# A change to a kernel

A Trainium2 kernel in Tile for eight cores. Each change is traced through the code before it is run; then its result is given, and at the end why.

## The inputs

From the reference program:

~~~python
D_MODEL = 1024
BATCH = 1
SEQ = 512
DEPTH = 1
PLE_DIM = 256
ROPE_THETA = 500000.0
EPS = 1e-6
NEG_INF = -1e30
MIX_WIDTH = D_MODEL
MLA_V_DIM = 64
MLA_NOPE_DIM = 64
MLA_ROPE_DIM = 32
MLA_QK_DIM = MLA_NOPE_DIM + MLA_ROPE_DIM
MLA_WIDTH = MIX_WIDTH // 2
MLA_HEADS = MLA_WIDTH // MLA_V_DIM
MLA_Q_RANK = 3 * D_MODEL // 8
MLA_KV_RANK = 4 * MLA_V_DIM
Q_BLOCK = 128
DIL_HEAD_DIM = 64
DIL_WIDTH = MIX_WIDTH - MLA_WIDTH
DIL_HEADS = DIL_WIDTH // DIL_HEAD_DIM
DIL_ROT_DIM = DIL_HEAD_DIM // 4
DIL_PATTERNS = ((128, 1), (512, 4), (2048, 16))
IN_SPLITS = (MLA_Q_RANK, MLA_KV_RANK, MLA_ROPE_DIM, DIL_WIDTH, DIL_WIDTH, DIL_WIDTH)
IN_WIDTH = sum(IN_SPLITS)
PEER_KEYS = 128
PEER_EXPERTS = PEER_KEYS * PEER_KEYS
PEER_HEADS = 8
PEER_QDIM = 128
PEER_HALF = PEER_QDIM // 2
PEER_TOPK = 16
PEER_CHUNK = 128
kernel_name = "hybrid_mla_dilswa_peer_encoder"
_first_inputs = setup_float32
_narrow_inputs = setup_float32
~~~

The reference program's inputs, by name, type and shape, before any split over the cores:

~~~text
x: bfloat16 [1, 512, 1024]
p: bfloat16 [1, 1, 512, 256]
g_mix: bfloat16 [1, 1024]
w_in: bfloat16 [1, 1024, 2208]
g_cq: bfloat16 [1, 384]
w_uq: bfloat16 [1, 384, 768]
g_ckv: bfloat16 [1, 256]
w_ukv: bfloat16 [1, 256, 1024]
g_out_mla: bfloat16 [1, 512]
g_out_dil: bfloat16 [1, 512]
w_out: bfloat16 [1, 1024, 1024]
g_ffn: bfloat16 [1, 1024]
w_peer_q: bfloat16 [1, 1024, 1024]
peer_keys1: bfloat16 [1, 128, 64]
peer_keys2: bfloat16 [1, 128, 64]
peer_u: bfloat16 [1, 16384, 1024]
peer_v: bfloat16 [1, 16384, 1024]
g_ple: bfloat16 [1, 1024]
w_ple_gate: bfloat16 [1, 1024, 1024]
w_ple_proj: bfloat16 [1, 256, 1024]
g_final: bfloat16 [1024]
~~~

## The kernel

This version passes the check below. Parts that the changes do not touch are left out, as marked.

~~~python
import numpy as np
import ml_dtypes
import concourse.bass as bass
from concourse import mybir
BF = mybir.dt.bfloat16
HF = mybir.dt.float16
F32 = mybir.dt.float32
I32 = mybir.dt.int32
ACT = mybir.ActivationFunctionType
ALU = mybir.AluOpType
AX = mybir.AxisListType
EPS = 1e-6
ALL = ("core_a", "core_b", "hbm")
GROUPS = [list(range(8))]
NEG = -30000.0
def input_shard_spec():
    return {
# ... lines 18 to 20 left out
        "w_peer_q": (None, None, ALL),
# ... lines 22 to 25 left out
def _mult(d):
    d = np.abs(d)
    c = (d <= 64).astype(np.float32)
    c += ((d % 4 == 0) & (d <= 256)).astype(np.float32)
    c += (d % 16 == 0).astype(np.float32)
    return c
def _rope_t(seq, rot):
    inv = 500000.0 ** (-np.arange(0, rot, 2, dtype=np.float32) / rot)
    ang = (np.arange(seq, dtype=np.float32)[:, None] * inv[None, :].astype(np.float32)).T
    c, s = np.cos(ang), np.sin(ang)
    return np.concatenate([c, c], 0), np.concatenate([-s, s], 0)
def kernel(tc, ins, outs):
    nc = tc.nc
    out = outs[0]
    bf = ml_dtypes.bfloat16
    pidx = np.arange(128)
    def pack(parts):
        cols, offs, o = [], {}, 0
        for nm, a in parts:
            a = np.ascontiguousarray(a).view(np.uint16).reshape(128, -1)
            cols.append(a)
            offs[nm] = (o, o + a.shape[1])
            o += a.shape[1]
        return np.concatenate(cols, 1).view(bf), offs, o
    pm = np.zeros((128, 96), np.float16)
    pd = np.zeros((128, 128), np.float16)
    for j in range(32):
        pm[64 + (j + 16) % 32, 64 + j] = 1
# ... lines 54 to 60 stand in the diff
    cm, sm = _rope_t(512, 32)
    cd, sd = _rope_t(512, 16)
    qs = 96.0 ** -0.5
# ... lines 64 to 72 stand in the diff
    NCAND = code.size
    sel = (pidx[:, None] % 16 == np.arange(16)[None, :]).astype(bf)
    cc_, offc, ncol = pack([("code", np.tile(code.astype(np.int32), (128, 1))),
                            ("sel", sel)])
    cc_d = nc.inline_tensor(cc_, name="c_c")
    ropeo = np.stack([np.concatenate([cm[:, 64 * c:64 * c + 64], sm[:, 64 * c:64 * c + 64]], 1) for c in range(8)])
    ropeo_d = nc.inline_tensor(ropeo.astype(np.float32), name="c_ro")
    x, w_in, out_t = ins["x"], ins["w_in"], out
    order = {mybir.EngineType.PE, mybir.EngineType.Activation, mybir.EngineType.DVE}
    with (tc.sbuf_pool(name="cst", bufs=1) as cp, tc.psum_pool(name="psum", bufs=1) as pp,
          tc.manual_schedule(engines=order)):
        nc.scalar.preload_act_table_set("natural_log_exp_and_others")
        SYNC = mybir.DependencyInfo(mybir.DependencyClass.Sync, mybir.DependencyReason.SCHED_ONLY)
        def ps(shape, dt, tag, name):
            return pp.tile(shape, dt, tag=tag, bufs={"mm": 4, "tr": 2, "u": 2}[tag], name=name)
        uT = cp.tile([128, 16, 8, 128], BF, name="uT")
        vsb = cp.tile([128, 16, 1024], BF, name="vsb")
        wq = cp.tile([128, 8, 128], BF, name="wq")
        wpl = cp.tile([128, 8, 1024], BF, name="wpl")
        cat = cp.tile([128, na], BF, name="cat")
        cct = cp.tile([128, ncol], BF, name="cct")
        gmix = cp.tile([128, 8], F32, name="gmix")
        gcol = cp.tile([128, 37], F32, name="gcol")
        hT = cp.tile([128, 8, 64], F32, name="hT")
        xnT = cp.tile([128, 8, 64], HF, name="xnT")
        pproj = cp.tile([128, 8, 64], F32, name="pproj")
        halves = cp.tile([128, 128], BF, name="halves")
        ones = cp.tile([128, 128], BF, name="ones")
        iotaM = cp.tile([128, 128, 16], BF, name="iotaM")
        iotai = cp.tile([128, 128], I32, name="iotai")
        iotar = cp.tile([128, 16, 16], BF, name="iotar")
        epst = cp.tile([128, 4], F32, name="epst")
        one = cp.tile([128, 1], F32, name="one")
        nc.vector.memset(one[:], 1.0)
        EPSC = {1024: 0, 384: 1, 256: 2, 512: 3}
        for n, c in EPSC.items():
            nc.vector.memset(epst[:, c:c + 1], n * EPS)
        def a_(nm, dt=BF):
            o0, o1 = offa[nm]
            return cat[:, o0:o1].bitcast(dt) if dt != BF else cat[:, o0:o1]
        def c_(nm, dt=BF):
            o0, o1 = offc[nm]
            return cct[:, o0:o1].bitcast(dt) if dt != BF else cct[:, o0:o1]
        def stat_r(dst, parts, n, ssp, nm):
            for i, (lh, a) in enumerate(parts):
                nc.tensor.matmul(ssp, lhsT=lh, rhs=a, start=(i == 0), stop=(i == len(parts) - 1))
            nc.scalar.activation(dst, ssp, ACT.Ln, bias=epst[:, EPSC[n]:EPSC[n] + 1])
            nc.scalar.activation(dst, dst, ACT.Exp, scale=-0.5)
        def bc(ap, k):
            return ap.unsqueeze(1).broadcast_to([128, k, ap.shape[-1]])
        def gb(cols, t):
            return cols.unsqueeze(2).broadcast_to([128, cols.shape[-1], t])
        with tc.sbuf_pool(name="front", bufs=1) as fp:
            xo = fp.tile([64, 1024], BF, name="xo")
# ... lines 127 to 132 stand in the diff
                out=wc[:, 2 * q:2 * q + 2, :],
                in_=w_in[0, 256 * q:256 * q + 256, 0:672].rearrange("(k p) c -> p k c", p=128)) for q in range(4)]
            pid = nc.scalar.partition_id()
# ... lines 136 to 144 left out
            bg = []
            def bload(o, i):
                d = nc.sync.dma_start(out=o, in_=i)
                if len(bg) >= 4:
                    tc.add_manual_dep(d.ins, bg[-4].ins.name, SYNC, reason="few loads in flight")
                bg.append(d)
# ... lines 151 to 159 stand in the diff
            nc.gpsimd.memset(dcs[0:64, 0, :], 0.125)
            nc.gpsimd.memset(dcs[64:128, 0, :], 1.0)
# ... lines 162 to 169 stand in the diff
            nc.vector.memset(wur[:, :, 0:64], 0.0)
            wukv = fp.tile([128, 2, 128], BF, name="wukv")
            bload(wukv[:], ins["w_ukv"][0, :, :].rearrange("(k p) c -> p k c", p=128))
            nc.sync.dma_start(out=rms[64:96, :, :].rearrange("p a c -> p (a c)"), in_=rm_d[:, :])
            gload(grow[24:32, 0:64], "g_out_mla", 64)
            gload(grow[24:32, 64:128], "g_out_dil", 64)
            gload(grow[0:8, :], "g_ffn", 128)
# ... lines 177 to 207 stand in the diff
            nc.vector.memset(halves[:], 0.0)
            nc.vector.memset(halves[0:64, 0:64], 1.0)
            nc.vector.memset(halves[64:128, 64:128], 1.0)
            dum = fp.tile([128, 512], BF, name="dum")
            nc.gpsimd.memset(dum[:], 0.0)
            def warm(n):
                w = ps([128, 512], F32, "u", f"warm{len(warmed)}")
                warmed.append(w)
                for _ in range(n):
                    nc.tensor.matmul(w[:], lhsT=ones[:], rhs=dum[:], start=True, stop=True)
            warmed = []
            csend = fp.tile([128, 6, 64], HF, name="csend")
            nc.vector.memset(csend[:, 5, :], 0.0)
            vd = fp.tile([128, 4, 128], HF, name="vd")
            nc.vector.memset(vd[:, :, 0:64], 1.0)
            vm = fp.tile([128, 4, 128], HF, name="vm")
            nc.vector.memset(vm[:, :, 64:128], 1.0)
# ... lines 225 to 230 stand in the diff
            sq = fp.tile([128, 8, 64], BF, tag="sq", bufs=2, name="sq0")
            xraw = fp.tile([128, 8, 64], BF, name="xraw")
            nc.vector.tensor_copy(xraw[:], tp[:])
            nc.vector.tensor_tensor(sq[:], xraw[:], xraw[:], ALU.mult)
            xg = fp.tile([128, 8, 64], F32, tag="xg", bufs=2, name="xg0")
            nc.vector.tensor_tensor(xg[:], xraw[:], gb(gmix[:], 64), ALU.mult)
            r0 = fp.tile([128, 64], F32, name="r0")
            ssp = ps([128, 64], F32, "u", "ss0")
            stat_r(r0[:], [(ones[:], sq[:, k, :]) for k in range(8)], 1024, ssp[:], "0")
            xoT = fp.tile([128, 8, 64], HF, name="xoT")
            xodone = nc.vector.tensor_tensor(xoT[:], xg[:], bc(r0[:], 8), ALU.mult)
            for d in wcl[2:]:
                tc.add_manual_dep(d.ins, xodone.ins.name, SYNC, reason="behind the broadcast of x")
            X0 = cp.tile([128, 8, 8, 64], HF, name="X0", tag="XT")
            with tc.collective(replica_groups=GROUPS, shared_outs=[X0[:]], sems=1, stream="x") as cc:
                inc = cc.remote_dma_broadcast_einops(
                    X0[:], xoT[:], remote_sem=cc.sems[0], repeat="R p k f -> S p k R f")
                cc.wait_inc(cc.sems[0], inc, acquire=[X0[:]])
            warm(10)
            nc.gpsimd.iota(iotaM[:], pattern=[[1, 128], [0, 16]], base=0, channel_multiplier=0,
                           allow_small_or_imprecise_dtypes=True)
# ... lines 252 to 262 stand in the diff
            def head(masked, nm):
                hd = Head()
                hd.masked, hd.nm = masked, nm
                hd.PT = fp.tile([128, 4, 4, 128], HF, name="PT" + nm)
                hd.P, hd.d = {}, {}
                return hd
            def score(hd, i):
                S = ps([128, 512], F32, "mm", f"S{hd.nm}{i}")
                nc.tensor.matmul(S[:], lhsT=hd.q[:, 128 * i:128 * i + 128], rhs=hd.k[:, :], start=True,
                                 stop=not hd.masked)
# ... lines 273 to 278 stand in the diff
                if hd.masked:
                    nc.scalar.activation(P[:], S[:], ACT.Exp, bias=m[:])
                else:
                    d = fp.tile([128, 1], F32, tag="d", name=f"d{hd.nm}{i}", bufs=4)
                    nc.scalar.activation(P[:], S[:], ACT.Exp, bias=m[:], accum_out=d[:])
                    hd.d[i] = d
                hd.P[i] = P
            def scale(hd, i):
                d, P = hd.d[i], hd.P[i]
                nc.vector.reciprocal(d[:], d[:])
                nc.vector.tensor_scalar(P[:], P[:], d[:], None, ALU.mult)
            def turn(hd, i):
                pt = ps([128, 4, 128], HF, "tr", f"pt{hd.nm}{i}")
                for kt in range(4):
                    nc.tensor.transpose(pt[:, 3 - kt, :], hd.P[i][:, 128 * kt:128 * kt + 128], identh)
                if hd.masked:
                    nc.vector.tensor_tensor(
                        hd.PT[:, :, i, :], pt[:],
                        t1[:, 128 * i:128 * i + 512].rearrange("p (a b) -> p a b", a=4), ALU.mult)
# ... lines 298 to 304 stand in the diff
                                     start=(kt == 0), stop=(kt == 3))
            def denom(hd, osl, dsl):
                hd.rec = fp.tile([128, 512], F32, name="rec" + hd.nm, tag="r" + hd.nm)
                nc.scalar.activation(hd.rec[osl, :], hd.O[dsl, :], ACT.Ln)
                nc.scalar.activation(hd.rec[osl, :], hd.rec[osl, :], ACT.Exp, scale=-1.0)
            def settle(hd, osl):
                nc.vector.tensor_tensor(osend[osl, :], hd.O[osl, :], hd.rec[osl, :], ALU.mult)
# ... lines 312 to 318 stand in the diff
                    nc.vector.tensor_scalar(uT[:, e, :, :].bitcast(I32), tpu[:].bitcast(I32), 0, None, ALU.bitwise_or)
            D, M = head(True, "d"), head(False, "m")
            D.v, M.v = vd, vm
            qkp = ps([128, 512], F32, "mm", "qkp")
# ... lines 323 to 325 left out
            qks = fp.tile([128, 512], HF, name="qks")
            nc.scalar.copy(qks[:], qkp[:])
            vps = ps([128, 4, 64], F32, "mm", "vdps")
            def vproj(i):
                for k in range(8):
                    nc.tensor.matmul(vps[:, i, :], lhsT=X0[:, k, 2 * i:2 * i + 2, :].rearrange("p a b -> p (a b)"),
                                     rhs=wd[:, k, 128:192], start=(k == 0), stop=(k == 7))
            vproj(0)
            qkr = ps([128, 512], F32, "mm", "qkr")
            nc.tensor.matmul(qkr[:], lhsT=a_("pd", HF), rhs=qks[:], start=True, stop=True)
            ra = fp.tile([128, 512], HF, tag="ra", name="ra_d")
            rb = fp.tile([128, 512], HF, tag="rb", name="rb_d")
            nc.vector.tensor_tensor(ra[:], qks[:], dcs[:, 0, :], ALU.mult)
            nc.vector.tensor_tensor(rb[:], qkr[:], dcs[:, 1, :], ALU.mult)
            D.q = fp.tile([64, 512], HF, name="qdT")
# ... lines 341 to 349 stand in the diff
                    if c < 5:
                        nc.tensor.matmul(ct[:, c, :], lhsT=wc[:, k, 128 * c:128 * c + 128], rhs=xoT[:, k, :],
                                         start=(k == 0), stop=(k == 7))
# ... lines 353 to 355 left out
            def mla_qk():
                qmp = ps([96, 512], F32, "mm", "qmp")
                qmr = ps([96, 512], F32, "mm", "qmr")
                for w, o in ((wuq, qmp), (wur, qmr)):
                    for k in range(3):
                        nc.tensor.matmul(o[:], lhsT=w[:, k, :], rhs=C[:, k, :, :].rearrange("p a b -> p (a b)"),
                                         start=(k == 0), stop=(k == 2))
                M.q = fp.tile([96, 512], HF, name="qmT")
                M.k = fp.tile([96, 512], HF, name="kmT")
                nc.scalar.mul(M.q[0:64, :], qmp[0:64, :], 96.0 ** -0.5)
                ram = fp.tile([128, 512], F32, name="ra_m", tag="rm")
                rbm = fp.tile([128, 512], F32, name="rb_m", tag="rd")
                nc.vector.tensor_tensor(ram[64:96, :], qmp[64:96, :], rms[64:96, 0, :], ALU.mult)
                nc.vector.tensor_tensor(rbm[64:96, :], qmr[64:96, :], rms[64:96, 1, :], ALU.mult)
                kps = ps([64, 512], F32, "mm", "kps")
                for k in range(2):
                    nc.tensor.matmul(kps[:], lhsT=wukv[:, k, 0:64],
                                     rhs=C[:, 3 + k, :, :].rearrange("p a b -> p (a b)"), start=(k == 0), stop=(k == 1))
                nc.vector.tensor_copy(M.k[64:96, :].rearrange("p (a b) -> p a b", a=8), C[64:96, 5, :, :])
                nc.scalar.copy(M.k[0:64, :], kps[:])
                nc.vector.tensor_tensor(M.q[64:96, :], ram[64:96, :], rbm[64:96, :], ALU.add)
            def mla_v():
                vpm = ps([128, 4, 64], F32, "mm", "vmps")
# ... lines 379 to 383 left out
                nc.scalar.copy(vm[:, :, 0:64], vpm[:])
            sqc = fp.tile([128, 5, 64], BF, name="sqc")
            nc.scalar.activation(sqc[:], ct[:, 0:5, :], ACT.Square)
# ... lines 387 to 450 stand in the diff
                    orecv[:], osend[:].rearrange("p (s f) -> p s f", s=8), remote_sem=cc.sems[0],
                    rearrange="R p S f -> S p R f")
                cc.wait_inc(cc.sems[0], inc, acquire=[orecv[:]])
            gps2 = ps([128, 32], BF, "u", "gpsb")
# ... lines 455 to 466 stand in the diff
            nc.vector.tensor_tensor(og[:], orecv[:], gb(gcol[:, G_OUT:G_OUT + 8], 64), ALU.mult)
            ro = fp.tile([128, 64], F32, name="ro")
            sso = ps([128, 64], F32, "tr", "sso")
            stat_r(ro[:], [(halves[:], sqo[:, k, :]) for k in range(8)], 512, sso[:], "o")
            mx = fp.tile([128, 8, 64], HF, name="mx")
            nc.vector.tensor_tensor(mx[:], og[:], bc(ro[:], 8), ALU.mult)
            sqh = fp.tile([128, 8, 64], BF, tag="sq", bufs=2, name="sqh")
            hg = fp.tile([128, 8, 64], F32, tag="xg", bufs=2, name="hg")
            ssh = ps([128, 64], F32, "tr", "ssh")
            for n in range(2):
                ch = slice(4 * n, 4 * n + 4)
                hp = ps([128, 4, 64], F32, "mm", f"hp{n}")
# ... lines 479 to 483 left out
                nc.vector.tensor_tensor(hT[:, ch, :], hp[:], xraw[:, ch, :], ALU.add)
                nc.scalar.activation(sqh[:, ch, :], hT[:, ch, :], ACT.Square)
                nc.vector.tensor_tensor(hg[:, ch, :], hT[:, ch, :], gb(gcol[:, G_FFN + 4 * n:G_FFN + 4 * n + 4], 64),
# ... lines 487 to 498 stand in the diff
                bload(wpl[:, 2 * q:2 * q + 2, :],
# ... lines 500 to 516 stand in the diff
            def onehot(j):
                o1 = qp.tile([128, 128, 16], BF, tag="o1", name=f"o1_{j}", bufs=2)
                o2 = qp.tile([128, 128, 16], BF, tag="o2", name=f"o2_{j}", bufs=2)
                def pb(s):
                    return pix[:, s, 16 * j:16 * j + 16].unsqueeze(1).broadcast_to([128, 128, 16])
                nc.vector.tensor_tensor(o2[:], iotaM[:], pb(1), ALU.is_equal)
                nc.vector.tensor_tensor(o1[:], iotaM[:], pb(0), ALU.is_equal)
                nc.vector.tensor_tensor(o1[:], o1[:], pb(2), ALU.mult)
                oh[j] = (o1, o2)
            def gates(j):
                o1, o2 = oh[j]
                Gs = qp.tile([128, 128, 16], BF, tag="Gs", name=f"Gs{j}", bufs=2)
                for t4 in range(4):
                    gp = ps([128, 4, 128], F32, ("tr", "u")[t4 % 2], f"gp{j}{t4}")
                    for t in range(4):
                        nc.tensor.matmul(gp[:, t, :], lhsT=o2[:, :, 4 * t4 + t], rhs=o1[:, :, 4 * t4 + t],
                                         start=True, stop=True)
                    nc.scalar.copy(Gs[:, :, 4 * t4:4 * t4 + 4].rearrange("p i t -> p t i"), gp[:])
                Gr = qp.tile([128, 8, 16, 16], BF, name=f"Gr{j}")
                with tc.collective(replica_groups=GROUPS, shared_outs=[Gr[:]], sems=1, stream=f"g{j % 2}") as cc:
                    inc = cc.remote_dma_broadcast_einops(
                        Gr[:].rearrange("p r i t -> p r (i t)"), Gs[:].rearrange("p (s i) t -> p s (i t)", s=8),
                        remote_sem=cc.sems[0], rearrange="R p S f -> S p R f")
                    cc.wait_inc(cc.sems[0], inc, acquire=[Gr[:]])
                Grs[j] = Gr
            def weigh(j):
                for e2 in range(2):
                    es = slice(8 * e2, 8 * e2 + 8)
                    nc.vector.tensor_tensor(A[:, es, j, :, :], A[:, es, j, :, :],
                                            Grs[j][:, :, es, :].rearrange("p r e t -> p e r t"), ALU.mult)
            yrs = {}
            ybs = {}
            def second(j, n):
                if n == 0:
                    ybs[j] = qp.tile([128, 1024], BF, tag="yb", name=f"yb{j}", bufs=2)
                yb = ybs[j]
                yp = ps([128, 512], F32, "mm", f"yp{j}{n}")
                for e in range(16):
                    nc.tensor.matmul(yp[:], lhsT=A[:, e, j, :, :].rearrange("p r t -> p (r t)"),
                                     rhs=vsb[:, e, 512 * n:512 * n + 512], start=(e == 0), stop=(e == 15))
                nc.scalar.copy(yb[:, 512 * n:512 * n + 256], yp[:, 0:256])
# ... lines 558 to 560 left out
                yr = qp.tile([128, 1024], BF, name=f"yr{j}", tag="yr", bufs=2)
                with tc.collective(replica_groups=GROUPS, shared_outs=[yr[:]], sems=1, stream=f"y{j % 2}") as cc:
                    inc = cc.remote_dma_broadcast_einops(
                        yr[:], yb[:], remote_sem=cc.sems[0], rearrange="R (S a) f -> S (R a) f")
                    cc.wait_inc(cc.sems[0], inc, acquire=[yr[:]])
# ... lines 566 to 569 left out
            def collect(j):
                js = slice(16 * j, 16 * j + 16)
                yr = yrs[j]
                yt = ps([128, 8, 16], F32, "u", f"yt{j}")
                for c in range(8):
                    nc.tensor.matmul(yt[:, c, :], lhsT=yr[:, 128 * c:128 * c + 128], rhs=c_("sel"), start=True, stop=True)
                nc.vector.tensor_tensor(hT[:, :, js], yt[:], hT[:, :, js], ALU.add)
                nc.vector.tensor_tensor(sqy[:, :, js], hT[:, :, js], hT[:, :, js], ALU.mult)
                nc.vector.tensor_tensor(hgy[:, :, js], hT[:, :, js], gb(gcol[:, G_PLE:G_PLE + 8], 16), ALU.mult)
            def finish_(j):
                js = slice(16 * j, 16 * j + 16)
# ... lines 581 to 588 stand in the diff
            nc.tensor.transpose(tpkk[:], kk[:], ident)
# ... lines 590 to 600 stand in the diff
                for bb in range(2):
                    b = 2 * b2 + bb
                    nc.tensor.matmul(sps[:, bb, :], lhsT=qsb[:, 128 * b:128 * b + 128], rhs=kblk[:],
# ... lines 604 to 608 left out
            for e in range(1, 7):
                first(e)
            vv = qp.tile([128, 4, 2, 16], F32, name="vv")
            for b in range(4):
                for s in range(2):
                    src = senc[:, b, 128 * s:128 * s + 128]
                    t2 = qp.tile([128, 128], F32, tag="t2", name=f"t2_{b}{s}", bufs=2)
# ... lines 616 to 623 left out
            idr = qp.tile([128, 8, 16, 16], BF, name="idr", tag="Gs", bufs=2)
            nc.scalar.copy(idr[:].rearrange("p a r k -> p (a r) k"),
# ... lines 626 to 628 left out
            for a, n1, n2 in blocks:
                nc.vector.tensor_tensor(
                    cand[:, :, o:o + n1 * n2].rearrange("p b (r c) -> p b r c", r=n1),
                    vv[:, :, 0, a:a + n1].unsqueeze(3).broadcast_to([128, 4, n1, n2]),
                    vv[:, :, 1, 0:n2].unsqueeze(2).broadcast_to([128, 4, n1, n2]), ALU.add)
# ... lines 634 to 651 left out
            eq = qp.tile([128, 8, 16, 16], BF, name="eq", tag="Gs", bufs=2)
            nc.vector.tensor_tensor(
                eq[:], rkb[:].rearrange("p s (b k) -> p (s b) k", b=4).unsqueeze(2).broadcast_to([128, 8, 16, 16]),
                iotar[:].unsqueeze(1).broadcast_to([128, 8, 16, 16]), ALU.is_equal)
            nc.vector.tensor_tensor(eq[:], eq[:], idr[:], ALU.mult)
            val = qp.tile([128, 3, 64], BF, name="val")
            for w in (8, 4, 2):
                nc.vector.tensor_tensor(eq[:, :, 0:w, :], eq[:, :, 0:w, :], eq[:, :, w:2 * w, :], ALU.add)
            nc.vector.tensor_tensor(val[:, 0:2, :].rearrange("p s (b k) -> p (s b) k", b=4), eq[:, :, 0, :],
                                    eq[:, :, 1, :], ALU.add)
            nc.scalar.activation(ge[:], ge[:], ACT.Exp)
            gs = qp.tile([128, 4], F32, name="gs")
            nc.vector.tensor_reduce(gs[:], ge[:], AX.X, ALU.add)
            nc.vector.reciprocal(gs[:], gs[:])
            nc.vector.tensor_tensor(val[:, 2, :].rearrange("p (b k) -> p b k", b=4), ge[:],
                                    gs[:].unsqueeze(2).broadcast_to([128, 4, 16]), ALU.mult)
            first(7)
            first(8)
            first(9)
            vt = [ps([16, 2 - q, 512], BF, ("tr", "u")[q], f"vt{q}") for q in range(2)]
            for b in range(4):
                for q in range(3):
                    nc.tensor.transpose(vt[q // 2][:, q % 2, 128 * b:128 * b + 128], val[:, q, 16 * b:16 * b + 16], ident)
# ... lines 675 to 678 left out
            pix = qp.tile([128, 3, 64], BF, name="pix")
            with tc.collective(replica_groups=GROUPS, shared_outs=[pix[:]], sems=1, stream="o") as cc:
                inc = cc.remote_dma_broadcast_einops(
# ... lines 682 to 699 stand in the diff
            onehot(1)
            first(13)
            gates(0)
            onehot(2)
# ... lines 704 to 716 stand in the diff
            collect(0)
            second(1, 1)
# ... lines 719 to 733 left out
            for n in range(2):
                gp2 = ps([128, 4, 64], F32, "mm", f"gate{n}")
                gps_.append(gp2)
                for c in range(4):
                    d0 = 128 * (4 * n + c)
                    for k in range(8):
                        nc.tensor.matmul(gp2[:, c, :], lhsT=wpl[:, k, d0:d0 + 128], rhs=hgy[:, k, :],
                                         start=(k == 0), stop=(k == 7))
                if n == 0:
                    finish_(3)
                    nc.scalar.preload_act_table_set("gelu_and_others")
            for n in range(2):
                ch = slice(4 * n, 4 * n + 4)
                nc.vector.tensor_tensor(gt[:, ch, :], gps_[n][:], bc(ry[:], 4), ALU.mult)
                nc.scalar.activation(gt[:, ch, :], gt[:, ch, :], ACT.Tanh, scale=0.5)
# ... lines 749 to 757 left out
            tpo = [ps([64, 512], F32, "mm", f"tpo{n}") for n in range(2)]
# ... lines 759 to 766 left out
            for n in range(2):
                of = qp.tile([64, 512], BF, name=f"of{n}")
# ... lines 769 to 773 left out
                with tc.collective(replica_groups=GROUPS, shared_outs=[ofull], sems=1, stream=f"y{n}") as cc:
                    inc = cc.remote_dma_broadcast_einops(
                        ofull, of[:], remote_sem=cc.sems[0], repeat="R p f -> S p R f")
                    cc.wait_inc(cc.sems[0], inc, acquire=[ofull])
                nc.sync.dma_start(out=out_t[0, :, 512 * n:512 * n + 512].rearrange("(r p) f -> p r f", p=64),
                                  in_=ofull)
~~~

## The check

Each version is built for the chip and then run in the instruction-level simulator with its race detector on. The run must end, and the outputs must be finite and agree with the reference within bounds. A version can fail by a data race, a semaphore race, a deadlock, NaN or inf, wrong values, a read of memory that it has not written, or a refusal by the build. The simulator fills memory that was never written with NaN and refuses most reads of bytes that still belong to an earlier tile. Tile gives a tile its slot at its first write; tiles of one tag take their slots in the order in which the code first writes them, while other ready work may be reordered; a deadlock over slots is found when the kernel is built.

## Change 1, to the kernel above

~~~diff
--- before.py
+++ after.py
@@ -54,7 +54,7 @@
     for b0 in (0, 64):
         for j in range(16):
             pd[b0 + (j + 8) % 16, b0 + j] = 1
-    ca, offa, na = pack([("identh", np.eye(128, dtype=np.float16)), ("ident", np.eye(128, dtype=bf)), ("pd", pd)])
+    ca, offa, na = pack([("identh", np.eye(128, dtype=np.float16)), ("ident", np.eye(128, dtype=bf)), ("pd", pd), ("pm", pm)])
     ca_d = nc.inline_tensor(ca, name="c_a")
     dd = np.arange(7)
     tb = _mult(128 * (dd[None, :, None] - 3) + pidx[None, None, :] - pidx[:, None, None])
@@ -64,9 +64,10 @@
     rm_d = nc.inline_tensor(np.concatenate([cm * qs, sm * qs], 1).astype(np.float16), name="c_rm")
     rd = np.concatenate([cd, sd], 1)
     rd_d = nc.inline_tensor(np.stack([rd * 0.125, rd]).astype(np.float16), name="c_rd")
-    cb, offb, nb = pack([
-        ("pm", pm), ("t1", tb.astype(bf))])
-    cb_d = nc.inline_tensor(cb, name="c_b")
+    tb = tb.reshape(128, 896)
+    nb = 896
+    cb_d = nc.inline_tensor(tb.astype(bf), name="c_b")
+    cn_d = nc.inline_tensor(np.where(tb == 0, NEG, 0.0).astype(bf), name="c_n")
     blocks = [(0, 1, 16), (1, 1, 8), (2, 2, 5), (4, 4, 3), (8, 8, 1)]
     code = np.concatenate(
         [((a + np.arange(n1))[:, None] * 16 + np.arange(n2)[None, :]).ravel() for a, n1, n2 in blocks])
@@ -127,6 +128,9 @@
             nc.sync.dma_start(out=xo[:], in_=x[0, :, :])
             growa = fp.tile([8, 128], BF, name="growa")
             nc.scalar.dma_start(out=growa[:], in_=ins["g_mix"][0, :].rearrange("(k p) -> k p", p=128))
+            growc = fp.tile([5, 128], BF, name="growc")
+            for o0, o1, nm in ((0, 3, "g_cq"), (3, 5, "g_ckv")):
+                nc.scalar.dma_start(out=growc[o0:o1, :], in_=ins[nm][0, :].rearrange("(k p) -> k p", p=128))
             nc.sync.dma_start(out=cat[:], in_=ca_d[:, :])
             wc = fp.tile([128, 8, 672], BF, name="wc")
             wcl = [nc.sync.dma_start(
@@ -151,9 +155,6 @@
             def gload(o, nm, p):
                 nc.sync.dma_start(out=o, in_=(ins[nm][0, :] if nm != "g_final" else ins[nm][:]).rearrange(
                     "(k p) -> k p", p=p))
-            growc = fp.tile([5, 128], BF, name="growc")
-            gload(growc[0:3, :], "g_cq", 128)
-            gload(growc[3:5, :], "g_ckv", 128)
             cbt = fp.tile([128, nb], BF, name="cbt")
             dcs = fp.tile([128, 2, 512], HF, name="dcs")
             rms = fp.tile([96, 2, 512], HF, name="rms")
@@ -162,8 +163,10 @@
             nc.gpsimd.memset(dcs[:, 1, :], 0.0)
             nc.sync.dma_start(out=dcs[0:16, :, :].rearrange("p a c -> p (a c)"), in_=rd_d[0, :, :])
             nc.sync.dma_start(out=dcs[64:80, :, :].rearrange("p a c -> p (a c)"), in_=rd_d[1, :, :])
+            tbneg = fp.tile([128, nb], BF, name="tbneg")
+            bload(tbneg[:], cn_d[:, :])
+            wcl.append(bg[-1])
             bload(cbt[:], cb_d[:, :])
-            wcl.append(bg[-1])
             wuq = fp.tile([128, 3, 96], BF, name="wuq")
             bload(wuq[:], ins["w_uq"][0, :, :].rearrange("(k p) c -> p k c", p=128))
             wur = fp.tile([128, 3, 96], BF, name="wur")
@@ -177,31 +180,32 @@
             gload(grow[8:16, :], "g_ple", 128)
             gload(grow[16:24, :], "g_final", 128)
             wout = fp.tile([128, 8, 1024], BF, name="wout")
-            uns = []
             pu, pv = ins["peer_u"], ins["peer_v"]
             def load_u(e):
-                un = cp.tile([128, 1024], BF, tag="un", bufs=6, name=f"un{e}")
-                bload(un[:], pu[0, 128 * e:128 * e + 128, :])
-                uns.append(un)
+                bload(vsb[:, e, :], pu[0, 128 * e:128 * e + 128, :])
             for e in range(6):
                 load_u(e)
-            wol = []
+            after_c = len(bg)
+            for e in range(6, 12):
+                load_u(e)
             for hf in range(2):
                 for r4 in range(2):
                     b0 = 512 * hf + 256 * r4
-                    wol.append(len(bg))
                     bload(wout[64 * hf:64 * hf + 64, 4 * r4:4 * r4 + 4, :],
                           ins["w_out"][0, b0:b0 + 256, :].rearrange("(r p) f -> p r f", p=64))
+            after_o = len(bg)
+            for e in range(12, 16):
+                load_u(e)
             kk = cp.tile([128, 128], BF, name="kk")
             bload(kk[:, 0:64], ins["peer_keys1"][0, :, :])
             bload(kk[:, 64:128], ins["peer_keys2"][0, :, :])
+            bload(wq[:], ins["w_peer_q"][0, :, :].rearrange("(k p) c -> p k c", p=128))
+            po = cp.tile([64, 256], BF, name="po")
+            bload(po[:], ins["p"][0, 0, :, :])
+            wpr = cp.tile([128, 2, 1024], BF, name="wpr")
+            bload(wpr[:], ins["w_ple_proj"][0, :, :].rearrange("(k p) c -> p k c", p=128))
             bload(cct[:], cc_d[:, :])
-            bload(wq[:], ins["w_peer_q"][0, :, :].rearrange("(k p) c -> p k c", p=128))
-            for e in range(6, 16):
-                load_u(e)
-            def b_(nm, dt=BF):
-                o0, o1 = offb[nm]
-                return cbt[:, o0:o1].bitcast(dt) if dt != BF else cbt[:, o0:o1]
+            bg_o = len(bg)
             identh, ident = a_("identh", HF), a_("ident")
             identf = cp.tile([128, 128], F32, name="identf")
             nc.vector.memset(ones[:], 1.0)
@@ -225,6 +229,8 @@
             gps = ps([128, 8], BF, "u", "gpsa")
             nc.tensor.transpose(gps[:], growa[:], ident[0:8, 0:8])
             nc.vector.tensor_scalar(gmix[:], gps[:], 32.0, None, ALU.mult)
+            gpc = ps([128, 37], BF, "u", "gpsc")
+            nc.tensor.transpose(gpc[:, 0:5], growc[:], ident[0:5, 0:5])
             tp = ps([128, 8, 64], BF, "tr", "tp_xo")
             for k in range(8):
                 nc.tensor.transpose(tp[:, k, :], xo[:, 128 * k:128 * k + 128], ident[0:64, 0:64])
@@ -252,11 +258,11 @@
             nc.gpsimd.iota(iotai[:], pattern=[[1, 128]], base=0, channel_multiplier=0)
             nc.gpsimd.iota(iotar[:], pattern=[[1, 16], [0, 16]], base=0, channel_multiplier=0,
                            allow_small_or_imprecise_dtypes=True)
-            t1 = b_("t1")
+            t1 = cbt[:]
+            for o0, o1, n in ((24, 27, 384), (27, 29, 256)):
+                nc.vector.tensor_scalar(gcol[:, o0:o1], gpc[:, o0 - 24:o1 - 24], float(n) ** 0.5, None, ALU.mult)
             nc.vector.tensor_copy(wur[:, :, 64:80], wuq[:, :, 80:96])
             nc.vector.tensor_copy(wur[:, :, 80:96], wuq[:, :, 64:80])
-            tbneg = fp.tile([128, 896], BF, name="tbneg")
-            nc.vector.tensor_scalar(tbneg[:], t1, 0.0, NEG, ALU.is_equal, ALU.mult)
             osend = fp.tile([128, 512], HF, name="osend")
             class Head:
                 pass
@@ -273,6 +279,8 @@
                 if hd.masked:
                     nc.tensor.matmul(S[:], lhsT=ident, rhs=tbneg[:, 128 * (3 - i):128 * (3 - i) + 512],
                                      start=False, stop=True)
+                exps(hd, i, S)
+            def exps(hd, i, S):
                 m = fp.tile([128, 1], F32, tag="m", name=f"m{hd.nm}{i}", bufs=4)
                 nc.vector.tensor_reduce(m[:], S[:], AX.X, ALU.max, negate=True)
                 P = fp.tile([128, 512], HF, tag="P", name=f"P{hd.nm}{i}", bufs=4)
@@ -298,7 +306,7 @@
                 else:
                     nc.scalar.copy(hd.PT[:, :, i, :], pt[:])
             def gather(hd):
-                hd.O = ps([128, 512], F32, "mm", "O" + hd.nm)
+                hd.O = ps([128, 512], F32, "u", "O" + hd.nm)
                 for kt in range(4):
                     nc.tensor.matmul(hd.O[:], lhsT=hd.v[:, kt, :],
                                      rhs=hd.PT[:, 3 - kt, :, :].rearrange("p a b -> p (a b)"),
@@ -312,7 +320,7 @@
             def turn_u(e, act=False):
                 tpu = ps([128, 8, 128], BF, "u", f"tpu{e}")
                 for k in range(8):
-                    nc.tensor.transpose(tpu[:, k, :], uns[e][:, 128 * k:128 * k + 128], ident)
+                    nc.tensor.transpose(tpu[:, k, :], vsb[:, e, 128 * k:128 * k + 128], ident)
                 if act:
                     nc.scalar.copy(uT[:, e, :, :], tpu[:])
                 else:
@@ -341,9 +349,6 @@
             D.k = fp.tile([64, 512], HF, name="kdT")
             nc.vector.tensor_tensor(D.k[:], ra[64:128, :], rb[64:128, :], ALU.add)
             nc.vector.tensor_tensor(D.q[:], ra[0:64, :], rb[0:64, :], ALU.add)
-            for i in range(1, 4):
-                vproj(i)
-            nc.scalar.copy(vd[:, :, 64:128], vps[:])
             ct = ps([128, 6, 64], F32, "mm", "ct")
             for c in (5, 0, 1, 2, 3, 4):
                 for k in range(8):
@@ -387,64 +392,69 @@
             krs = fp.tile([96, 64], HF, name="krs")
             nc.scalar.copy(krs[64:96, :], ct[64:96, 5, :])
             lo, hi = slice(0, 64), slice(64, 128)
-            score(D, 0)
-            gpc = ps([128, 37], BF, "u", "gpsc")
-            nc.tensor.transpose(gpc[:, 0:5], growc[:], ident[0:5, 0:5])
-            for o0, o1, n in ((24, 27, 384), (27, 29, 256)):
-                nc.vector.tensor_scalar(gcol[:, o0:o1], gpc[:, o0 - 24:o1 - 24], float(n) ** 0.5, None, ALU.mult)
             cg = fp.tile([128, 8, 64], F32, tag="xg", bufs=2, name="cg")
             nc.vector.tensor_tensor(cg[:, 0:5, :], ct[:, 0:5, :], gb(gcol[:, G_CQ:G_CQ + 5], 64), ALU.mult)
+            vproj(1)
             rc = fp.tile([128, 2, 64], F32, name="rc")
             ssc = ps([128, 2, 64], F32, "u", "ssc")
-            stat_r(rc[:, 0, :], [(ones[:], sqc[:, k, :]) for k in range(3)], 384, ssc[:, 0, :], "q")
-            stat_r(rc[:, 1, :], [(ones[:], sqc[:, k, :]) for k in range(3, 5)], 256, ssc[:, 1, :], "k")
-            nc.vector.tensor_tensor(csend[:, 0:3, :], cg[:, 0:3, :], bc(rc[:, 0, :], 3), ALU.mult)
-            nc.vector.tensor_tensor(csend[:, 3:5, :], cg[:, 3:5, :], bc(rc[:, 1, :], 2), ALU.mult)
+            for i, ks in ((0, (0, 1, 2)), (1, (3, 4))):
+                for k in ks:
+                    nc.tensor.matmul(ssc[:, i, :], lhsT=ones[:], rhs=sqc[:, k, :], start=(k == ks[0]), stop=(k == ks[-1]))
+            for i, n in ((0, 384), (1, 256)):
+                nc.scalar.activation(rc[:, i, :], ssc[:, i, :], ACT.Ln, bias=epst[:, EPSC[n]:EPSC[n] + 1])
+            nc.scalar.activation(rc[:], rc[:], ACT.Exp, scale=-0.5)
             krp = ps([96, 64], F32, "tr", "krp")
-            pmh = b_("pm", HF)
+            pmh = a_("pm", HF)
             nc.tensor.matmul(krp[:], lhsT=pmh[64:96, :], rhs=krs[64:96, :], start=True, stop=True)
             kra = fp.tile([96, 128], F32, name="kra")
             nc.vector.tensor_tensor(kra[64:96, 0:64], krs[64:96, :], ropeo_t[64:96, 0:64], ALU.mult)
             nc.vector.tensor_tensor(kra[64:96, 64:128], krp[64:96, :], ropeo_t[64:96, 64:128], ALU.mult)
-            csdone = nc.vector.tensor_tensor(csend[64:96, 5, :], kra[64:96, 0:64], kra[64:96, 64:128], ALU.add)
-            for w in wol:
-                tc.add_manual_dep(bg[w].ins, csdone.ins.name, SYNC, reason="behind the broadcast of c")
+            nc.vector.tensor_tensor(csend[64:96, 5, :], kra[64:96, 0:64], kra[64:96, 64:128], ALU.add)
+            nc.vector.tensor_tensor(csend[:, 3:5, :], cg[:, 3:5, :], bc(rc[:, 1, :], 2), ALU.mult)
+            csdone = nc.vector.tensor_tensor(csend[:, 0:3, :], cg[:, 0:3, :], bc(rc[:, 0, :], 3), ALU.mult)
+            for d in bg[after_c:after_o]:
+                tc.add_manual_dep(d.ins, csdone.ins.name, SYNC, reason="behind the broadcast of c")
             C = fp.tile([128, 6, 8, 64], HF, name="C")
             with tc.collective(replica_groups=GROUPS, shared_outs=[C[:]], sems=1, stream="c") as cc:
                 inc = cc.remote_dma_broadcast_einops(
                     C[:], csend[:], remote_sem=cc.sems[0], repeat="R p k f -> S p k R f")
                 cc.wait_inc(cc.sems[0], inc, acquire=[C[:]])
+            score(D, 0)
+            vproj(2)
+            vproj(3)
+            nc.scalar.copy(vd[:, :, 64:128], vps[:])
             score(D, 1)
             score(D, 2)
             turn(D, 0)
             score(D, 3)
-            turn_u(0, True)
             turn(D, 1)
-            turn_u(1, True)
+            turn_u(0)
             turn(D, 2)
+            turn(D, 3)
+            turn_u(1)
+            gather(D)
+            denom(D, hi, lo)
             mla_qk()
-            turn(D, 3)
+            settle(D, hi)
             mla_v()
-            score(M, 0)
-            score(M, 1)
-            score(M, 2)
-            gather(D)
+            turn_u(2, True)
+            for i in range(4):
+                score(M, i)
+            turn_u(3)
             scale(M, 0)
             turn(M, 0)
-            score(M, 3)
             scale(M, 1)
             turn(M, 1)
-            turn_u(2)
             scale(M, 2)
             turn(M, 2)
             scale(M, 3)
             turn(M, 3)
-            denom(D, hi, lo)
-            turn_u(3)
+            turn_u(4)
             gather(M)
-            settle(D, hi)
             nc.scalar.copy(osend[0:64, 0:256], M.O[0:64, 0:256])
-            nc.vector.tensor_copy(osend[0:64, 256:512], M.O[0:64, 256:512])
+            osdone = nc.vector.tensor_copy(osend[0:64, 256:512], M.O[0:64, 256:512])
+            for d in bg[after_o:bg_o]:
+                tc.add_manual_dep(d.ins, osdone.ins.name, SYNC, reason="behind the exchange of o")
             orecv = fp.tile([128, 8, 64], HF, name="orecv")
             with tc.collective(replica_groups=GROUPS, shared_outs=[orecv[:]], sems=1, stream="o") as cc:
                 inc = cc.remote_dma_broadcast_einops(
@@ -455,12 +465,10 @@
             nc.tensor.transpose(gps2[:], grow[:], ident[0:32, 0:32])
             for o0, o1, p0, n in ((0, 24, 0, 1024), (29, 37, 24, 512)):
                 nc.vector.tensor_scalar(gcol[:, o0:o1], gps2[:, p0:p0 + o1 - o0], float(n) ** 0.5, None, ALU.mult)
-            turn_u(4)
             nc.gpsimd.tensor_copy(identf[:], ident)
-            turn_u(5, True)
+            turn_u(5)
             turn_u(6, True)
             turn_u(7)
-            turn_u(8, True)
             sqo = fp.tile([128, 8, 64], BF, tag="sq", bufs=2, name="sqo")
             nc.vector.tensor_tensor(sqo[:], orecv[:], orecv[:], ALU.mult)
             og = fp.tile([128, 8, 64], F32, tag="xg", bufs=2, name="og")
@@ -487,12 +495,15 @@
                                         ALU.mult)
             rh = fp.tile([128, 64], F32, name="rh")
             stat_r(rh[:], [(ones[:], sqh[:, k, :]) for k in range(8)], 1024, ssh[:], "h")
-            xndone = nc.vector.tensor_tensor(xnT[:], hg[:], bc(rh[:], 8), ALU.mult)
+            XT = cp.tile([128, 8, 8, 64], HF, name="XT", tag="XT")
+            for n in range(2):
+                ks = slice(4 * n, 4 * n + 4)
+                xndone = nc.vector.tensor_tensor(xnT[:, ks, :], hg[:, ks, :], bc(rh[:], 4), ALU.mult)
+                with tc.collective(replica_groups=GROUPS, shared_outs=[XT[:, :, ks, :]], sems=1, stream="xc"[n]) as cc:
+                    inc = cc.remote_dma_broadcast_einops(
+                        XT[:, :, ks, :], xnT[:, ks, :], remote_sem=cc.sems[0], repeat="R p k f -> S p R k f")
+                    cc.wait_inc(cc.sems[0], inc, acquire=[XT[:, :, ks, :]])
             first_late = len(bg)
-            po = cp.tile([64, 256], BF, name="po")
-            bload(po[:], ins["p"][0, 0, :, :])
-            wpr = cp.tile([128, 2, 1024], BF, name="wpr")
-            bload(wpr[:], ins["w_ple_proj"][0, :, :].rearrange("(k p) c -> p k c", p=128))
             for e in range(0, 16, 2):
                 bload(vsb[:, e:e + 2, :], pv[0, 128 * e:128 * e + 256, :].rearrange("(e p) d -> p e d", p=128))
             for q in range(4):
@@ -500,17 +511,17 @@
                       ins["w_ple_gate"][0, 256 * q:256 * q + 256, :].rearrange("(k p) c -> p k c", p=128))
             for d in bg[first_late:]:
                 tc.add_manual_dep(d.ins, xndone.ins.name, SYNC, reason="behind the broadcast of h")
-            XT = cp.tile([128, 8, 8, 64], HF, name="XT", tag="XT")
-            with tc.collective(replica_groups=GROUPS, shared_outs=[XT[:]], sems=1, stream="x") as cc:
-                inc = cc.remote_dma_broadcast_einops(
-                    XT[:], xnT[:], remote_sem=cc.sems[0], repeat="R p k f -> S p R k f")
-                cc.wait_inc(cc.sems[0], inc, acquire=[XT[:]])
         with tc.sbuf_pool(name="peer", bufs=1, reuse_waits="tile") as qp:
             A = qp.tile([128, 16, 4, 8, 16], BF, name="A", tag="A")
-            def first(e):
-                ap = ps([128, 512], F32, "mm", f"ap{e}")
-                for k in range(8):
+            aps = {}
+            def first(e, ks=range(8)):
+                if ks[0] == 0:
+                    aps[e] = ps([128, 512], F32, "mm", f"ap{e}")
+                ap = aps[e]
+                for k in ks:
                     nc.tensor.matmul(ap[:], lhsT=uT[:, e, k, :], rhs=XT[:, :, k, :], start=(k == 0), stop=(k == 7))
+                if ks[-1] < 7:
+                    return
                 nc.scalar.activation(A[:, e, :, :, :].rearrange("p j r t -> p r j t"),
                                      ap[:].rearrange("p (r j t) -> p r j t", r=8, j=4), ACT.Gelu)
             Grs, oh = {}, {}
@@ -581,8 +592,19 @@
                 ssy = ps([128, 16], F32, "u", f"ssy{j}")
                 stat_r(ry[:, js], [(ones[:], sqy[:, k, js]) for k in range(8)], 1024, ssy[:], f"y{j}")
             nc.scalar.preload_act_table_set("gelu_and_others")
-            for e in range(9, 16):
+            tp = ps([128, 2, 64], BF, "tr", "tp_p")
+            for k in range(2):
+                nc.tensor.transpose(tp[:, k, :], po[:, 128 * k:128 * k + 128], ident[0:64, 0:64])
+            pT = cp.tile([128, 2, 64], BF, name="pT")
+            nc.vector.tensor_copy(pT[:], tp[:])
+            for e in range(8, 16):
                 turn_u(e, e % 3 == 1)
+            pj = ps([128, 8, 64], F32, "tr", "pj")
+            for c in range(8):
+                for k in range(2):
+                    nc.tensor.matmul(pj[:, c, :], lhsT=wpr[:, k, 128 * c:128 * c + 128], rhs=pT[:, k, :],
+                                     start=(k == 0), stop=(k == 1))
+            nc.scalar.mul(pproj[:], pj[:], 0.5)
             kblk = qp.tile([128, 256], BF, name="kblk")
             nc.vector.memset(kblk[:], 0.0)
             tpkk = ps([128, 128], BF, "u", "tpkk")
@@ -590,11 +612,14 @@
             nc.vector.tensor_copy(kblk[0:64, 0:128], tpkk[0:64, :])
             nc.vector.tensor_copy(kblk[64:128, 128:256], tpkk[64:128, :])
             qps = ps([128, 512], F32, "mm", "qps")
-            for k in range(8):
-                nc.tensor.matmul(qps[:], lhsT=wq[:, k, :], rhs=XT[:, :, k, :], start=(k == 0), stop=(k == 7))
+            for ks in (range(4), range(4, 8)):
+                for k in ks:
+                    nc.tensor.matmul(qps[:], lhsT=wq[:, k, :], rhs=XT[:, :, k, :], start=(k == 0), stop=(k == 7))
+                if ks[0] == 0:
+                    first(0, ks)
             qsb = qp.tile([128, 512], HF, name="qsb")
             nc.vector.tensor_copy(qsb[:], qps[:])
-            first(0)
+            first(0, range(4, 8))
             senc = qp.tile([128, 4, 256], F32, name="senc")
             for b2 in range(2):
                 sps = ps([128, 2, 256], F32, "tr", f"sps{b2}")
@@ -682,18 +707,7 @@
                     pix[:].rearrange("p s t -> p (s t)"), vsend[:].rearrange("p r s t -> p r (s t)"),
                     remote_sem=cc.sems[0], rearrange="R k S f -> S (R k) f")
                 cc.wait_inc(cc.sems[0], inc, acquire=[pix[:]])
-            tp = ps([128, 2, 64], BF, "u", "tp_p")
-            for k in range(2):
-                nc.tensor.transpose(tp[:, k, :], po[:, 128 * k:128 * k + 128], ident[0:64, 0:64])
-            pT = cp.tile([128, 2, 64], BF, name="pT")
-            nc.scalar.copy(pT[:], tp[:])
             first(10)
-            pj = ps([128, 8, 64], F32, "u", "pj")
-            for c in range(8):
-                for k in range(2):
-                    nc.tensor.matmul(pj[:, c, :], lhsT=wpr[:, k, 128 * c:128 * c + 128], rhs=pT[:, k, :],
-                                     start=(k == 0), stop=(k == 1))
-            nc.scalar.mul(pproj[:], pj[:], 0.5)
             onehot(0)
             first(11)
             first(12)
@@ -704,13 +718,13 @@
             first(14)
             first(15)
             gates(1)
-            nc.scalar.preload_act_table_set("natural_log_exp_and_others")
             weigh(0)
             onehot(3)
             gates(2)
             second(0, 0)
             weigh(1)
             gates(3)
+            nc.scalar.preload_act_table_set("natural_log_exp_and_others")
             second(0, 1)
             weigh(2)
             second(1, 0)
~~~

### Trace

1. The diff, in order.
- `pm` moves into the pack behind `cat` (96 more columns). `t1` becomes the whole of `cbt`. `tbneg` becomes a host constant loaded by DMA.
- `growc` loads move to `nc.scalar.dma_start`, and `gpc` (tag u) moves ahead of `tp_xo`.
- The ring `un` (6 buffers) goes. `load_u` now writes `vsb[:, e, :]`. The loads are regrouped with `after_c`, `after_o`, `bg_o`.
- The mask add is unchanged, `exps` is split out, and `gather` takes its PSUM tile from tag u.
- `turn_u` reads `vsb[:, e, ...]`.
- `vproj(1..3)` move. The c statistics share one Exp. New deps hang on `csdone` and `osdone`. The order of score, turn and `turn_u` changes.
- `turn_u(8)` leaves the front section.
- The broadcast of h splits into two collectives over `XT[:, :, ks, :]`, streams "x" and "c". `po`, `wpr` load earlier.
- `first` takes `ks`. `turn_u` for e 8..15, `tp_p`, `pj` stand at the head of the peer section. One table preload moves.

2. Does `pm` survive the move? `pack` views float16 as uint16, 96 words per row, and `a_("pm", HF)` bitcasts the same span. `cat` is loaded whole by `cat[:], ca_d[:, :]` before `krp`. `pmh[64:96, :]` keeps its rows. Closed.

3. Is the mask constant the same? `_mult` gives shape (128, 7, 128), reshaped to (128, 896). `np.where(tb == 0, NEG, 0.0)` in bf16 equals the old product after the same rounding. `tbneg` is written by `bload` before the first `score(D, 0)`; the tracked DMA orders it. Closed by that load.

4. Could `gpc` starve tag u? Its two slots go to gpsa, gpsc, ss0, warm. gpsa frees after `gmix`. gpsc frees after the DVE write of `gcol[:, 24:29]`, which follows `xodone` on the DVE and needs nothing from the later PE warm matmuls. ss0 frees after the ACT Ln. There is no cycle whichever slot warm takes. `growc` rows 0..2 hold 384 values and rows 3..4 hold 256; the transpose reads 5 rows.

5. Tag mm around `vps`: qkp, vdps, qkr, ct fill the four slots. S of D0 takes one already read, and `vps` stays live through `vproj(2)`, `vproj(3)` and the copy to `vd`. Before that copy only D0 needs a slot, and the `qks` copy has freed qkp. Each `vps[:, i, :]` group runs k 0..7 closed in itself, so a `first_mm` clearing bank bits cannot hurt a finished group: the Trainium skill's page on PSUM says bits are cleared, not data. No fault.

6. Tag u with `hd.O`: tpu0, tpu1, Od, tpu2, tpu3, tpu4, Om. Od takes a slot freed by the DVE copy of tpu0. tpu3 may need Od free; its readers are `denom(D, hi, lo)` and `settle(D, hi)`, both coded before `turn_u(3)`, and they need only `gather(D)`. Om needs a slot of tpu3 or tpu4 after its copy. gpsb and tpu5 follow the `osend` copies. It terminates.

7. The manual deps: loads u6..u11 and `wout` wait for `csdone`. Does `csdone` need any of them? It needs `ct`, `rc`, `gcol`, from `wc`, `growc`, `cat`, all earlier. Loads u12..15, `kk`, `wq`, `po`, `wpr`, `cct` wait for `osdone`, which needs `turn_u(0..4)`, so u0..u4, loaded before `after_c`. No cycle.

8. The split broadcast: ks = 0..3 then 4..7, each `xnT[:, ks, :]` of shape [128, 4, 64] into [128, 8, 4, 64] of `XT`. `qps` runs k 0..3, then `first(0, range(4))`, then k 4..7; the two accumulate in different mm banks with `start=(k == 0)` once each. Correct sums. `pj` fills 8*64*4 = 2048 bytes, one bank, with closed groups per c.

9. Who owns the bytes that `turn_u` reads? `bload(vsb[:, e, :], pu[0, 128 * e:128 * e + 128, :])` puts u there for e 0..15. Later in the front section, unchanged, stands `bload(vsb[:, e:e + 2, :], pv[0, 128 * e:128 * e + 256, :]...)` for e = 0, 2, ..., 14, writing v over all sixteen blocks. Trips by hand:
- e = 0: `turn_u(0)` and `turn_u(1)` are coded during attention, before the v load; the overwrite waits for those reads. Right.
- e = 6: `turn_u(6)` and `turn_u(7)` stand after the exchange of o, still before the v load. Right.
- e = 8: no `turn_u(8)` stands before the load. The diff removes the one in the front section, and the remaining calls are `for e in range(8, 16): turn_u(e, e % 3 == 1)` in the peer section, after the load.
- e = 14: `turn_u(14)` and `turn_u(15)`, likewise after.

10. Might the read still see u? Dependencies follow the order in which the code records accesses: the v load is a write after the u write, and `turn_u(8)` is then a read after the v write, so it waits for v to land. The `xndone` dep only delays the v loads, and the transposes wait on them. There is no cycle and no race, as every access is tracked. `turn_u(8)` therefore transposes v rows 1024..1151 into `uT[:, 8, :, :]`, and so on to block 15. The old ring `un` had kept u apart from `vsb`.

11. What follows from that? `first(8)`..`first(15)` compute Gelu of x with v rows in place of u rows. `A[:, 8:16]` is finite but unrelated to the reference, and `weigh` and `second` multiply it by the right gates and v. Half of each core's expert blocks carry wrong activations, which enter `hT` through `collect` and from there the output. The magnitudes look ordinary, so no NaN arises.

12. Remaining: after `first(15)`, `gelu` stays loaded until after `gates(3)`; all `first` calls precede it, and only copies lie between. Space shrinks by the ring, 6*2048 bytes. Nothing here fails earlier.

13. Weighing: the overwritten u in blocks 8..15 is certain on every schedule and is ordered, so it is no race; the split broadcast and slot reuse close. The forecast is finite wrong values, the one doubt being whether the expert term is large enough to exceed the bounds.

Verdict before the run: it gives wrong values (chance of passing: 5 in 100).

### Result

The version deadlocked.

~~~text
concourse.bass_interp.DeadlockException: Deadlock detected!
Tile rb_m_504 (needed by I-506, InstTensorTensor from kernel.py::374) is waiting for a slot of tag 'rd' of pool 'front' (bufs=1); all of that tag's slots are held by recd_489.
If the tiles on a line above must be live at the same time, raise bufs= for their tag or give some of them another tag.
Core 0, ins I-191, InstDMACopy from kernel.py::151 deadlocked waiting for instruction I-620, InstTensorCopy from kernel.py::455 to complete in instruction I-191
Core 0, ins I-192, InstDMACopy from kernel.py::151 deadlocked waiting for instruction I-620, InstTensorCopy from kernel.py::455 to complete in instruction I-192
Core 0, ins I-196, InstDMACopy from kernel.py::151 deadlocked waiting for instruction I-191, InstDMACopy from kernel.py::151 to complete in instruction I-196
Core 0, ins I-197, InstDMACopy from kernel.py::151 deadlocked waiting for instruction I-192, InstDMACopy from kernel.py::151 to complete in instruction I-197
Core 0, ins I-198, InstDMACopy from kernel.py::151 deadlocked waiting for instruction I-620, InstTensorCopy fr
~~~

## Trying a fix

`rb_m` (I-506, line 374) waits for the single slot of tag `rd`, held by `recd`: `denom` builds the tag as `"r" + hd.nm`, which for D is `rd`. The change codes `denom(D, hi, lo)`, `mla_qk()`, `settle(D, hi)`. DVE keeps code order, so the `rbm` product stands before the `settle` product, the last reader of `recd`: a circle. The DMA lines follow: the loads, I-191 first, wait for I-620, the `osend` copy, which is never reached; the message is cut. A repair can put the last read of `recd` ahead of `rb_m`; moving `settle` up needs no space, unlike another tag. No printed call runs `denom(M, ...)`, so `rm` is clear. Steps 9 to 11 found a second fault: blocks 8..15 are turned after v overwrites `vsb`. Those turns must precede the v loads.

~~~diff
--- before.py
+++ after.py
@@ -435,6 +435,6 @@
             gather(D)
             denom(D, hi, lo)
+            settle(D, hi)
             mla_qk()
-            settle(D, hi)
             mla_v()
             turn_u(2, True)
@@ -504,4 +504,6 @@
                         XT[:, :, ks, :], xnT[:, ks, :], remote_sem=cc.sems[0], repeat="R p k f -> S p R k f")
                     cc.wait_inc(cc.sems[0], inc, acquire=[XT[:, :, ks, :]])
+            for e in range(8, 16):
+                turn_u(e, e % 3 == 1)
             first_late = len(bg)
             for e in range(0, 16, 2):
@@ -598,6 +600,4 @@
             pT = cp.tile([128, 2, 64], BF, name="pT")
             nc.vector.tensor_copy(pT[:], tp[:])
-            for e in range(8, 16):
-                turn_u(e, e % 3 == 1)
             pj = ps([128, 8, 64], F32, "tr", "pj")
             for c in range(8):
~~~

`settle` needs only `Od` and `recd`, both finished by earlier PE and ACT work, so `rb_m` finds its slot free. The eight moved turns need u8..u15, whose loads wait at most for `osdone`, already passed; each v load then waits for the reads of its two blocks. No tile or byte is added, and tag u still frees by the copy of each `tpu`. What remains is a fault hidden behind the deadlock, chiefly in the split broadcast or left-out lines. Chance of passing: 77 in 100.

The patched version passed the check.

The pass confirms that both circular waiting and any wrong values from `vsb` are gone from the patched version, which was not run on a chip; neither hunk was tested alone. It cures the fault. Given up: the `rbm` product can no longer precede `settle(D, hi)` on DVE, and the eight turns now precede `tp_p`. A tag of its own for `rb_m`, at 2048 bytes per partition, was the other place to mend.

## Why change 1 failed

The rule comes from the stated slot behaviour: tiles of one tag are first written in code order, and a slot passes on only after the last use of the tile that holds it. An engine that `manual_schedule` orders keeps code order too, so that last use must not stand behind the first write of the next tile that needs that slot. Before the change `mla_qk()` came well before `denom(D, hi, lo)`, and the add into `M.q[64:96, :]` freed the slot.

The second fault has another rule: a tracked read returns what the last write coded before it left. The ring `un` had kept u apart from v.

On a chip. The build stops while the instructions are being ordered, so no program exists and nothing reaches a chip.

The trace in hindsight. No step visited the SBUF tag `rd`. Step 6 came nearest: it said of `hd.O` that `denom` and `settle` are "both coded before `turn_u(3)`, and they need only `gather(D)`", and closed with "It terminates." It assumed that `settle` could run once its data was ready, though the printed order puts `mla_qk()` between the two. Both that `settle` needs only `gather(D)` and that the sequence terminates are therefore false. Step 12's "Nothing here fails earlier", read of the whole version, is false too, and so is step 13's claim that "the split broadcast and slot reuse close", as far as it covers the slot of `rd`.

Steps 9 to 11 found a second fault that the printed lines bear out. Its wrong values were not run, because the deadlock comes first. The patched version does not have it: `turn_u(8)` to `turn_u(15)` now stand before the v loads. Step 13 ranked that fault first because the earlier one was never looked for.

To carry over. When a change reorders helper calls, list the tiles of each tag those helpers use that has fewer slots than tiles, computed tag names included. Then check that the last use of the tile holding a slot does not wait for the first write of the tile that needs that slot, either through its data or by standing behind that write on an engine that keeps code order.
